# A change to a kernel

A Trainium2 kernel in raw Bass. Each change is traced through the code before it is run; then its result is given, and at the end why.

## The inputs

From the reference program:

~~~python
D_MODEL = 1024
BATCH = 1
SEQ = 512
DEPTH = 1
DEC_BATCH = 1
DEC_SEQ = 1024
PAST_LEN = 128
HEAD_DIM = 64
N_HEADS = D_MODEL // HEAD_DIM
A_HEADS = N_HEADS // 2
A_KV_HEADS = 2
A_GROUP = A_HEADS // A_KV_HEADS
A_RADIUS = 128
B_HEADS = N_HEADS - A_HEADS
B_DILATIONS = ((128, 1), (512, 4), (2048, 16))
A_WIDTH = A_HEADS * HEAD_DIM
A_KV_WIDTH = A_KV_HEADS * HEAD_DIM
B_WIDTH = B_HEADS * HEAD_DIM
MIX_WIDTH = A_WIDTH + B_WIDTH
IN_WIDTH = A_WIDTH + 2 * A_KV_WIDTH + 3 * B_WIDTH
N_EXPERTS = 16
N_GROUPS = 4
EXPERTS_PER_GROUP = N_EXPERTS // N_GROUPS
TOP_K = 2
D_EXPERT = 256
D_SHARED = 256
DEEPNORM_ALPHA = (2 * DEPTH) ** 0.25
DEEPNORM_BETA = (8 * DEPTH) ** -0.25
LN_EPS = 1e-5
RMS_EPS = 1e-6
kernel_name = "hybrid_bidir_window_dilated_moe_encoder"
_drawn_inputs = setup_inputs
def setup_inputs(seed: int = 0) -> dict:
    key = jax.random.key(seed)
    ks = jax.random.split(key, 22)
    nrm = jax.random.normal
    f32 = jnp.float32
    col_scale = jnp.concatenate([
        jnp.ones((A_WIDTH + A_KV_WIDTH,), f32),
        jnp.full((A_KV_WIDTH,), DEEPNORM_BETA, f32),
        jnp.ones((2 * B_WIDTH,), f32),
        jnp.full((B_WIDTH,), DEEPNORM_BETA, f32)])
    return {
        "x_prompt": nrm(ks[0], (BATCH, SEQ, D_MODEL), f32),
        "x_sample": nrm(ks[1], (DEC_BATCH, DEC_SEQ, D_MODEL), f32),
        "w_in": nrm(ks[2], (DEPTH, D_MODEL, IN_WIDTH), f32) * D_MODEL ** -0.5 * col_scale,
        "sink_a": nrm(ks[3], (DEPTH, A_HEADS), f32),
        "norm_a": 1.0 + 0.02 * nrm(ks[4], (DEPTH, A_WIDTH), f32),
        "norm_b": 1.0 + 0.02 * nrm(ks[5], (DEPTH, B_WIDTH), f32),
        "w_out": nrm(ks[6], (DEPTH, MIX_WIDTH, D_MODEL), f32) * MIX_WIDTH ** -0.5 * DEEPNORM_BETA,
        "ln1_g": 1.0 + 0.02 * nrm(ks[7], (DEPTH, D_MODEL), f32),
        "ln1_b": 0.02 * nrm(ks[8], (DEPTH, D_MODEL), f32),
        "w_router": nrm(ks[9], (D_MODEL, N_EXPERTS), f32) * D_MODEL ** -0.5,
        "router_bias": 0.01 * nrm(ks[10], (N_EXPERTS,), f32),
        "w_gate": nrm(ks[11], (DEPTH, N_EXPERTS, D_MODEL, D_EXPERT), f32) * D_MODEL ** -0.5,
        "w_up": nrm(ks[12], (DEPTH, N_EXPERTS, D_MODEL, D_EXPERT), f32) * D_MODEL ** -0.5,
        "w_down": nrm(ks[13], (DEPTH, N_EXPERTS, D_EXPERT, D_MODEL), f32) * D_EXPERT ** -0.5 * DEEPNORM_BETA,
        "ws_gate": nrm(ks[14], (DEPTH, D_MODEL, D_SHARED), f32) * D_MODEL ** -0.5,
        "ws_up": nrm(ks[15], (DEPTH, D_MODEL, D_SHARED), f32) * D_MODEL ** -0.5,
        "ws_down": nrm(ks[16], (DEPTH, D_SHARED, D_MODEL), f32) * D_SHARED ** -0.5 * DEEPNORM_BETA,
        "ln2_g": 1.0 + 0.02 * nrm(ks[17], (DEPTH, D_MODEL), f32),
        "ln2_b": 0.02 * nrm(ks[18], (DEPTH, D_MODEL), f32),
    }
def setup_inputs(seed=0):
    import zlib
    import numpy as np
    out = dict(_drawn_inputs(seed))
    spreads = {}
    factors = {}
    for name, (base, spread) in spreads.items():
        noise = np.random.default_rng([zlib.crc32(name.encode()), seed]).standard_normal(out[name].shape)
        drawn = base * np.exp(spread * noise) if base else spread * noise
        out[name] = __import__('jax').numpy.asarray(drawn.astype(out[name].dtype))
    for name, factor in factors.items():
        out[name] = (out[name] * factor).astype(out[name].dtype)
    return out
~~~

## The kernel

This version passes the check below. Parts that the changes do not touch are left out, as marked.

~~~python
import numpy as np
import concourse.bass as bass
from concourse import mybir
from contextlib import ExitStack
FP32 = mybir.dt.float32
FP32R = mybir.dt.float32r
I32 = mybir.dt.int32
U32 = mybir.dt.uint32
ALU = mybir.AluOpType
ACT = mybir.ActivationFunctionType
AX = mybir.AxisListType
P = 128
D = 1024
KD = D // P
SEQS = ((0, 512), (512, 1024))
TOKENS = 1536
TILES = TOKENS // P
GROUPS = TOKENS // 512
HD = 64
PAIRS = 4
OW = HD + 2
NE = 16
# ... lines 23 to 31 left out
SLOT_TILES = (2 * TOKENS + NE * (ST - 1)) // ST // 2 * 2 + 2
MIN_PAIRS = 2 * TOKENS // ST // 2
# ... lines 34 to 39 stand in the diff
    slopes = np.exp2(-8.0 * h / 16).astype(np.float32)
    p = np.arange(P)[:, None]
    hd8 = np.float32(8.0)
    def table(step, ok, slope, mult=None):
        t = -slope * np.abs(step).astype(np.float32)
        if mult is not None:
            t = t + np.log(np.maximum(mult, 1)).astype(np.float32)
        return np.where(ok, hd8 * t, np.float32(-1e37)).astype(np.float32)
# ... lines 48 to 51 left out
    tab_a = np.stack([np.stack([table(rel_a, np.abs(rel_a) <= A_RADIUS, slopes[0::2][i + 4 * half])
                                for half in range(2)], 1) for i in range(PAIRS)])
    tab_1 = np.stack([np.stack([table(rel_1, np.abs(rel_1) <= B_RADIUS, slopes[1::2][2 * i + half])
                                for half in range(2)], 1) for i in range(PAIRS)])
    tab_2 = np.stack([np.stack([table(4 * rel_2, mult2 > 0, slopes[1::2][2 * i + half], mult2)
                                for half in range(2)], 1) for i in range(PAIRS)])
# ... lines 58 to 65 left out
def encoder_layer(nc, x, w_in, sink, norm_a, norm_b, w_out, ln1_g, ln1_b, w_router, router_bias,
# ... lines 67 to 73 left out
    with ctx:
        def isb(name, *shape):
            return ctx.enter_context(nc.sbuf_tensor(name, list(shape), I32))
        def cut(tensor):
            at = [0]
            def take(*dims):
                n = int(np.prod(dims))
                v = tensor[:, at[0]:at[0] + n]
                at[0] += n
                assert at[0] <= tensor.shape[1], (tensor.name, at[0])
                if len(dims) == 2:
                    v = v.rearrange("p (a b) -> p a b", b=dims[1])
                if len(dims) == 3:
                    v = v.rearrange("p (a b c) -> p a b c", b=dims[1], c=dims[2])
                return v
# ... lines 89 to 91 left out
        keep = ctx.enter_context(nc.sbuf_tensor("keep", [P, 1088], FP32))
        take, _ = cut(keep)
# ... lines 94 to 98 left out
        w_rt = take(KD, NE)
        rbias = take(NE)
        nsink = take(8)
        gains = take(KD)
        minus_half = take(1)
        eps_ln = take(1)
        eps_rms = take(1)
# ... lines 106 to 115 left out
        RAW = 2 * D + KD * D
        with ExitStack() as phase:
            ab = phase.enter_context(nc.sbuf_tensor("ab", [P, 45456], FP32))
            take, move = cut(ab)
            w_v = take(KD, 640)
            xin = take(2, D)
            xts = take(2, KD, P)
            vst = take(2, 512)
            move(RAW)
# ... lines 125 to 132 stand in the diff
            t1 = take(2, 256)
            t2 = take(2, 384)
# ... lines 135 to 137 left out
            wka = ost[0].rearrange("p a b c -> p (a b c)")[:, 0:1024].rearrange("p (k c) -> p k c", c=P)
        with ExitStack() as phase:
            c_raw = phase.enter_context(nc.sbuf_tensor("c_raw", [P, RAW], FP32))
            take, _ = cut(c_raw)
# ... lines 142 to 155 stand in the diff
            mL = take(3, 8)
            mR = take(2, 8)
            mW = take(3, 8)
            ssq = take(2, 2)
            rms = take(2, 2)
# ... lines 161 to 171 stand in the diff
        sg = take(2, 512)
        hx = take(2, 512)
        raw_gu = take(KD, 2 * DE)
        raw_d = take(2, D)
        slab = take(2, D)
        base = take(TILES, D)
        with ExitStack() as phase:
            r_work = phase.enter_context(nc.sbuf_tensor("r_work", [P, 2 * GU], FP32))
            take, _ = cut(r_work)
# ... lines 181 to 201 left out
        xg_hi, xg_lo = split_pair(ctx, "xgT", KD * 2 * P)
        wd_hi, wd_lo = split_pair(ctx, "w_dn", 2 * D)
        h_hi, h_lo = split_pair(ctx, "hT", 2 * 512)
        xg = ctx.enter_context(nc.sbuf_tensor("xg", [P, 2, D], FP32))
        gu1 = split_pair(ctx, "w_gu1", GU)
        w_gu = (gu0, gu1)
        take, move = cut(d_work)
        ob = take(2, D)
        ln2g = take(D)
        ln2b = take(D)
        zb = take(D)
        bst2 = take(2, 2, 6)
        mv2 = take(2, 2)
        rstd2 = take(2, 1)
        def whole(t, w):
            return t[:].rearrange("p (k c) -> p k c", c=w)
        def plain(a):
            return a.bitcast(FP32)
        bank = [ctx.enter_context(nc.psum_tensor(f"bank{b}", [P, 512], FP32)) for b in range(8)]
        names = """c_loaded wv_loaded wk_loaded wa_loaded wb_loaded x_ld0 x_ld1 xt_made xts_ready
            xT_ready v_made v_ready vb_st0 vb_st1 proj_made proj_ready ta_loaded t1_loaded t2_loaded
            v1_loaded v2_loaded qk_made biased exp_done pT_made pT_ready pv_made o_ready units_begun
            oA_st o1_st o2_st wo_loaded wr_loaded ones_ready y_zeroed
            wo_hi wo_lo od_ld0 od_ld1 xr_ld0 xr_ld1 x1_st0 x1_st1 op_made res_done oT_made oT_hi oT_lo om_ready
            merge_need merge_exp merged squares rms_rstd ln_var ln_rstd x1_ready x1T_made x1T_ready
            lg_made lg_ready lgexp_done
# ... lines 228 to 234 stand in the diff
        kinds = []
        for half in range(2):
            hp = slice(HD * half, HD * half + HD)
# ... lines 238 to 244 left out
        for half in range(2):
            hp = slice(HD * half, HD * half + HD)
# ... lines 247 to 256 left out
        for half in range(2):
            hp = slice(HD * half, HD * half + HD)
            for s0, L in SEQS:
                qs = QB[hp, s0:s0 + L].rearrange("c (s r) -> c r s", r=4)
                ks = KB[hp, s0:s0 + L].rearrange("c (s r) -> c r s", r=4)
# ... lines 262 to 281 left out
        def _(sp):
# ... lines 283 to 342 left out
            for c, part in enumerate((w_out[0:256], w_out[256:512])):
                sp.dma_start(raw_o[HD * c:HD * c + HD, 0:4, :], part.rearrange("(i p) n -> p i n", p=HD))\
                  .then_inc(S["wo_loaded"], 16)
            sp.dma_start(raw_o[:, 4:8, :], w_out[512:1024].rearrange("(k p) n -> p k n", p=P))\
              .then_inc(S["wo_loaded"], 16)
            for c in range(2):
                sp.dma_start(gains[HD * c:HD * c + HD, 0:4],
                             norm_a[256 * c:256 * c + 256].rearrange("(i p) -> p i", p=HD),
                             allow_slow_non_contiguous=True).then_inc(S["wo_loaded"], 16)
            sp.dma_start(gains[:, 4:8], norm_b.rearrange("(k p) -> p k", p=P),
                         allow_slow_non_contiguous=True).then_inc(S["wo_loaded"], 16)
# ... lines 354 to 364 left out
            def store_o(kind, i):
                c0 = (2 * PAIRS * kind) * OW
                sem = S[("oA_st", "o1_st", "o2_st")[kind]]
# ... lines 368 to 402 left out
            sp.wait_ge(S["oA_st"], 16 * PAIRS + 16)
            sp.wait_ge(S["o1_st"], 16 * PAIRS + 16)
            sp.wait_ge(S["o2_st"], 48 * PAIRS + 48)
            od_ld, xr_ld = (S["od_ld0"], S["od_ld1"]), (S["xr_ld0"], S["xr_ld1"])
            sp.wait_ge(S["o_ready"], 18 * PAIRS)
            sp.wait_ge(S["pT_ready"], UNITS * PAIRS)
# ... lines 409 to 417 left out
            def c_step(t, s, ok):
                if ok(2):
                    sp.wait_ge(S["merged"], t + 1)
                    sp.dma_start(odt[:, s, :], od_t[t + 2]).then_inc(od_ld[s], 16)
                if ok(1):
                    if not isinstance(t, int) or t > 0:
                        sp.wait_ge(S["res_done"], t)
                    sp.dma_start(xr[:, 1 - s, :], x_t[t + 1]).then_inc(xr_ld[1 - s], 16)
            for t in range(2):
                c_step(t, t, lambda d: True)
                if t == 0:
                    sp.wait_ge(S["wo_lo"], 16)
# ... lines 430 to 437 left out
            for q in range(SHARED_TILES):
# ... lines 439 to 444 left out
                if q == 4:
                    sp.wait_ge(S["ej_ready"], 1)
                    sp.wait_ge(S["wg_lo"], KD)
                    first = sp.value_load(ej_i[0:1, 0:1], min_val=0, max_val=NE - 1)
# ... lines 449 to 455 left out
            def load_gu(j):
                e = sp.value_load(ej_i[0:1, bass.ds(j, 1)], min_val=0, max_val=NE - 1)
                sp.wait_ge(S["wg_lo"], j * KD + KD)
# ... lines 459 to 464 left out
            sp.dma_start(ln2g, ln2_g.partition_broadcast(P)).then_inc(S["ln2_loaded"], 16)
            sp.dma_start(ln2b, ln2_b.partition_broadcast(P)).then_inc(S["ln2_loaded"], 16)
            out_st = (S["out_st0"], S["out_st1"])
            for t in range(TILES):
                sp.wait_ge(S["fin_ready"], t + 1)
# ... lines 470 to 473 left out
        def _(pe):
            def transposes(src, banks, sem):
# ... lines 476 to 569 left out
            with pe.Fori(0, PAIRS - 1) as i:
                pair(i, False)
            pair(PAIRS - 1, True)
            pe.wait_ge(S["o_ready"], 18 * PAIRS)
            pe.wait_ge(S["pT_ready"], UNITS * PAIRS)
            pe.wait_ge(S["wr_loaded"], 96)
            def three(o, w_hi, w_lo, x_hi, x_lo, first, last):
                nc.tensor.matmul(o, w_hi, x_hi, start=first, stop=False)
                nc.tensor.matmul(o, w_hi, x_lo, start=False, stop=False)
# ... lines 579 to 590 stand in the diff
                last.then_inc(S["op_made"], 1)
            def x1t(t, s, first=False, banks=bank[2:4]):
                pe.wait_ge(S["x1_ready"], t + 1)
                if not first:
                    pe.wait_ge(S["x1T_ready"], t)
                transposes(x1s[:, s, :], banks, S["x1T_made"])
            def ot(t, s, first=False):
                pe.wait_ge(S["om_ready"], t + 1)
                if not first:
                    pe.wait_ge(S["oT_lo"], t)
                transposes(om[:, s, :], bank[5:7], S["oT_made"])
            def rt(t, first=False):
                pe.wait_ge(S["x1T_ready"], t + 1)
                if not first:
                    pe.wait_ge(S["lg_ready"], t)
                for k in range(KD):
                    last = nc.tensor.matmul(bank[4][:, 0:NE], x1T[:, k, :], w_rt[:, k, :],
                                            start=k == 0, stop=k == KD - 1)
# ... lines 609 to 622 stand in the diff
                for s in range(2):
                    c_step(2 * i + 4 + s, s, lambda d: True, 4)
            for t in range(TILES - 2, TILES):
                c_step(t, t % 2, lambda d, t=t: 0 <= t + d < TILES, t)
            def dxt(src, half, q, n):
                if n >= SHARED_TILES:
                    pe.wait_ge(S["g_ld"], (q - (SHARED_TILES - 1)) * 32)
                else:
                    pe.wait_ge(S["rows_ld"], 16 * (q + 1))
# ... lines 632 to 638 stand in the diff
                    pe.wait_ge(S["table_ready"], 1)
                transposes(src[:, half, :], bank[2:4], S["xgT_made"])
            def dgu(q, s, n):
                pe.wait_ge(S["xg_lo"], 2 * q + 2)
                if n == 0 or n >= SHARED_TILES:
                    pe.wait_ge(S["wg_lo"], KD if n == 0 else (q - (SHARED_TILES - 2)) * KD)
# ... lines 645 to 650 left out
                for f in range(4):
                    o = bank[f // 2][:, 256 * (f % 2):256 * (f % 2) + 256]
                    for k in range(KD):
                        last = three(o, w_hi[:, k, P * f:P * f + P], w_lo[:, k, P * f:P * f + P],
                                     x_hi[:, k, :], x_lo[:, k, :], k == 0, k == KD - 1)
                last.then_inc(S["gx_made"], 1)
            def ddn(q, s, half, n):
# ... lines 658 to 665 left out
                for k in range(2):
                    for c in range(2):
                        a, b = s * 512 + k * 256 + half * P, k * D + 512 * c
                        last = three(bank[4 + 2 * half + c][:], h_hi[:, a:a + P], h_lo[:, a:a + P],
                                     wd_hi[:, b:b + 512], wd_lo[:, b:b + 512], k == 0, k == 1)
                last.then_inc(S["dx_made"], 1)
# ... lines 672 to 677 stand in the diff
                if not last:
                    dxt(src, 0, q + 1, n + 1)
# ... lines 680 to 682 left out
                    dxt(src, 1, q + 1, n + 1)
                if n > 0:
# ... lines 685 to 691 stand in the diff
                    pe.wait_ge(S["cum_need"], 1)
                    pe.wait_ge(S["xg_lo"], 2 * q + 4)
# ... lines 694 to 719 left out
        def _(act):
            def copy(o, i):
                return nc.scalar.activation(o, i, ACT.Copy)
            def two_banks(dst, banks, sem):
                copy(dst[:, 0:4, :], banks[0][:].rearrange("p (k c) -> p k c", c=P))
                copy(dst[:, 4:8, :], banks[1][:].rearrange("p (k c) -> p k c", c=P)).then_inc(sem, 1)
# ... lines 726 to 753 left out
            def exps(u, i):
                kind, half, tile, q, k, n, tab, v = kinds[u]
                act.wait_ge(S["biased"], i * UNITS + u + 1)
                nc.scalar.activation(prob[:, u % 2, 0:n], prob[:, u % 2, 0:n], ACT.Exp, scale=-1.0,
                                     bias=ost[kind][:, tile, half, HD:HD + 1],
                                     accum_out=ost[kind][:, tile, half, HD + 1:HD + 2])\
                  .then_inc(S["exp_done"], 1)
            def results(q, i):
                kind, half, tile = kinds[4 * q][0:3]
# ... lines 763 to 770 stand in the diff
                    if g + 2 < UNITS:
                        exps(g + 2, i)
# ... lines 773 to 778 left out
            with act.Fori(0, PAIRS - 1) as i:
                pair(i, False)
            pair(PAIRS - 1, True)
            act.wait_ge(S["o_ready"], 18 * PAIRS)
# ... lines 783 to 795 stand in the diff
            def norm(t, s):
                act.wait_ge(S["merged"], t + 1)
                for h in range(2):
                    last = nc.scalar.activation(bank[7][:], om[:, s, 512 * h:512 * h + 512], ACT.Square,
                                                scale=512 ** -0.5, accum_out=ssq[:, s, h:h + 1])
                    if h == 0:
                        act.drain()
                last.then_inc(S["squares"], 1)
                act.wait_ge(S["rms_rstd"], t + 1)
                for h in range(2):
                    last = nc.scalar.activation(om[:, s, 512 * h:512 * h + 512], om[:, s, 512 * h:512 * h + 512],
                                                ACT.Copy, scale=rms[:, s, h:h + 1])
                last.then_inc(S["om_ready"], 1)
            def high(dst, at, step, banks, sem):
                view = dst[:].rearrange("p (k c) -> p k c", c=step)[:, at // step:at // step + KD,
                                                                  at % step:at % step + P]
                copy(view[:, 0:4, :], banks[0][:].rearrange("p (k c) -> p k c", c=P))
                copy(view[:, 4:8, :], banks[1][:].rearrange("p (k c) -> p k c", c=P)).then_inc(sem, 1)
            def oT_high(t, s):
                act.wait_ge(S["oT_made"], t + 1)
                high(oT_hi, s * D, P, bank[5:7], S["oT_hi"])
            def lg(t):
                act.wait_ge(S["lg_made"], t + 1)
                copy(logits[:, t, :], bank[4][:, 0:NE]).then_inc(S["lg_ready"], 1)
            def x1t(t, banks=bank[2:4]):
                act.wait_ge(S["x1T_made"], t + 1)
                two_banks(x1T, banks, S["x1T_ready"])
# ... lines 823 to 854 stand in the diff
                c_step(t, t % 2, lambda d, t=t: 0 <= t + d < TILES)
                gu_high(0, t - 2, gu1)
            with act.Fori(0, TILES // 2 - 3) as i:
# ... lines 858 to 864 stand in the diff
                act.wait_ge(S["xgT_made"], 2 * q + half + 1)
                high(xg_hi, half * P, 2 * P, bank[2:4], S["xg_hi"])
            def gu_split(q, s, n):
# ... lines 868 to 872 left out
                for k in range(KD):
# ... lines 874 to 884 left out
            def y_rows(q, half, n):
                act.wait_ge(S["dx_made"], 2 * q + half + 1)
                if half == 0:
                    act.wait_ge(S["gcol_ready"], q - (SHARED_TILES - 1))
                act.wait_ge(S["y_st0" if half == 0 else "y_st1"], (q - (SHARED_TILES - 1)) * 16)
                for c in range(2):
                    last = nc.scalar.activation(slab[:, half, 512 * c:512 * c + 512], bank[4 + 2 * half + c][:],
                                                ACT.Copy, scale=gcol[:, half:half + 1])
# ... lines 893 to 896 left out
            def base_set(q):
                for h in range(2):
                    nc.scalar.activation(base[:, 2 * q + h, :], slab[:, h, :], ACT.Copy, scale=ALPHA)\
                      .then_inc(S["base_set"], 1)
            def d_step(q, s, n, last=False):
# ... lines 902 to 913 left out
                    act.wait_ge(S["rows_ld"], 16 * (q + 1))
                    base_set(q)
# ... lines 916 to 938 stand in the diff
            act.wait_ge(S["table_ready"], 1)
# ... lines 940 to 953 left out
        def _(dve):
# ... lines 955 to 957 left out
            V.memset(eps_ln, LN_EPS)
            V.memset(eps_rms, RMS_EPS)
            V.memset(minus_half, -0.5).then_inc(S["ones_ready"], 1)
            def bias(u, i):
                kind, half, tile, q, k, n, tab, v = kinds[u]
                if u % 24 == 0:
                    dve.wait_ge(S[("ta_loaded", "t1_loaded", "t2_loaded")[kind]], i * 16 + 16)
                    first = (16, 16, 48)[kind]
                    dve.wait_ge(S[("oA_st", "o1_st", "o2_st")[kind]], i * first + first)
                dve.wait_ge(S["qk_made"], i * UNITS + u + 1)
                dve.sem_inc(S["units_begun"], 1)
                V.tensor_tensor_reduce(out=prob[:, u % 2, 0:n], in0=bank[u % 2][:, 0:n], in1=tab,
                                       scale=-(HD ** -0.5), scalar=BIG, op0=ALU.add, op1=ALU.min,
                                       accum_out=ost[kind][:, tile, half, HD:HD + 1]).then_inc(S["biased"], 1)
            def pT(u, i):
                kind, half, tile, q, k, n, tab, v = kinds[u]
                dve.wait_ge(S["pT_made"], i * UNITS + u + 1)
                if all(r == P for r, _ in v):
                    last = V.tensor_copy(probT[:, u % 2, 0:n], bank[2 + u % 2][:, 0:n])
                else:
                    for c, (r, _) in enumerate(v):
# ... lines 979 to 986 stand in the diff
                        bias(g + 2 - UNITS, i + 1)
# ... lines 988 to 994 left out
            with dve.Fori(0, PAIRS - 1) as i:
                pair(i, False)
            pair(PAIRS - 1, True)
            dve.wait_ge(S["wr_loaded"], 96)
            dve.wait_ge(S["o_ready"], 18 * PAIRS)
            dve.wait_ge(S["oA_st"], 16 * PAIRS + 16)
            dve.wait_ge(S["o1_st"], 16 * PAIRS + 16)
            dve.wait_ge(S["o2_st"], 48 * PAIRS + 48)
# ... lines 1003 to 1016 stand in the diff
                          for a in (dst, hi))
                for c in range(2):
                    last = V.tensor_tensor(dv[:, 4 * c:4 * c + 4, :],
                                           banks[c][:].rearrange("p (k c) -> p k c", c=P),
                                           plain(hv[:, 4 * c:4 * c + 4, :]), ALU.subtract)
                last.then_inc(sem, 1)
            def oT_low(t, s):
                dve.wait_ge(S["oT_hi"], t + 1)
                low(oT_lo, oT_hi, s * D, P, bank[5:7], S["oT_lo"])
            def residual(t, s, n):
# ... lines 1027 to 1029 left out
                for c in range(2):
                    last = V.scalar_tensor_tensor(res[:, 512 * c:512 * c + 512], xr[:, s, 512 * c:512 * c + 512],
                                                  ALPHA, bank[c][:], ALU.mult, ALU.add)
                last.then_inc(S["res_done"], 1)
            def ln1_stats(t, s):
                dve.drain()
                for c in range(2):
                    V.bn_stats(bst[:, c, :], res[:, 512 * c:512 * c + 512])
                dve.drain()
                V.bn_aggr(mv[:, s, :], bst.rearrange("p a b -> p (a b)")).then_inc(S["ln_var"], 1)
            def ln1_apply(t, s, n):
# ... lines 1041 to 1046 stand in the diff
                 .then_inc(S["x1_ready"], 1)
            def heads(s):
                return odt[:, s, :].rearrange("p (k h e) -> p k h e", k=3, e=OW)
            def merge_max(t, s, n):
                dve.wait_ge(od_ld[s], n)
                nm = heads(s)[:, :, :, HD]
                V.tensor_tensor(mM[:, 0, :], nm[:, 0, :], nsink, ALU.min)
                V.tensor_tensor(mM[:, 1, :], nm[:, 1, :], nm[:, 2, :], ALU.min)
                dve.drain()
                V.tensor_tensor(mD[:, 0:2, :], mM, nm[:, 0:2, :], ALU.subtract)
                V.tensor_tensor(mD[:, 2, :], mM[:, 1, :], nm[:, 2, :], ALU.subtract)
                V.tensor_tensor(mD[:, 3, :], mM[:, 0, :], nsink, ALU.subtract).then_inc(S["merge_need"], 1)
            def merge_factors(t, s):
                dve.wait_ge(S["merge_exp"], t + 1)
                V.tensor_tensor(mL, mD[:, 0:3, :], heads(s)[:, :, :, HD + 1], ALU.mult)
                dve.drain()
                V.tensor_tensor(mR[:, 0, :], mL[:, 0, :], mD[:, 3, :], ALU.add)
                V.tensor_tensor(mR[:, 1, :], mL[:, 1, :], mL[:, 2, :], ALU.add)
                dve.drain()
                V.reciprocal(mR, mR)
                dve.drain()
                V.tensor_tensor(mW[:, 0:2, :], mD[:, 0:2, :], mR, ALU.mult)
                V.tensor_tensor(mW[:, 2, :], mD[:, 2, :], mR[:, 1, :], ALU.mult)
                dve.drain()
            def merge_rows(t, s):
                o2 = junk2.rearrange("p (h e) -> p h e", e=HD)
                V.tensor_tensor(om[:, s, 512:1024].rearrange("p (h e) -> p h e", e=HD), heads(s)[:, 1, :, 0:HD],
                                mW[:, 1, :].unsqueeze(2).to_broadcast([P, 8, HD]), ALU.mult)
                V.tensor_tensor(o2, heads(s)[:, 2, :, 0:HD],
                                mW[:, 2, :].unsqueeze(2).to_broadcast([P, 8, HD]), ALU.mult)
                V.tensor_tensor(om[:, s, 0:512].rearrange("p (h e) -> p h e", e=HD), heads(s)[:, 0, :, 0:HD],
# ... lines 1078 to 1108 stand in the diff
            for t in range(TILES - 2, TILES):
                c_step(t, t % 2, t // 2, lambda d, t=t: 0 <= t + d < TILES)
            def xg_low(q, half):
                dve.wait_ge(S["xg_hi"], 2 * q + half + 1)
                low(xg_lo, xg_hi, half * P, 2 * P, bank[2:4], S["xg_lo"])
            def gu_split(q, s, n):
                flat = raw_gu.rearrange("p k f -> p (k f)")
                w_hi, w_lo = w_gu[s]
                for k in range(KD):
                    w = slice(512 * k, 512 * k + 512)
                    dve.wait_ge(S["wg_hi"], (q - 5) * KD + (k + 1))
                    V.tensor_tensor(w_lo[:, w], flat[:, w], plain(w_hi[:, w]), ALU.subtract)\
                     .then_inc(S["wg_lo"], 1)
            def dn_split(q, n):
                flat = raw_d.rearrange("p k n -> p (k n)")
                for c in range(4):
                    w = slice(512 * c, 512 * c + 512)
                    dve.wait_ge(S["wd_hi"], c + 1 if n == 0 else (q - 5) * 4 + (c + 1))
                    V.tensor_tensor(wd_lo[:, w], flat[:, w], plain(wd_hi[:, w]), ALU.subtract)\
                     .then_inc(S["wd_lo"], 1)
            def add_shared(q, half):
                dve.wait_ge(S["dx_made"], 2 * q + half + 1)
                dve.wait_ge(S["base_set"], 2 * q + half + 1)
                for c in range(2):
                    b = base[:, 2 * q + half, 512 * c:512 * c + 512]
                    last = V.tensor_tensor(b, b, bank[4 + 2 * half + c][:], ALU.add)
                last.then_inc(S["y_read0" if half == 0 else "y_read1"], 1)
            def d_step(q, s, n, last=False):
# ... lines 1137 to 1147 left out
                V.tensor_tensor(hx[:, s, :], sg[:, s, :], bank[1][:], ALU.mult).then_inc(S["hx_made"], 1)
                if not last:
                    xg_low(q + 1, 0)
# ... lines 1151 to 1160 stand in the diff
                               for a in (val, tmp, rk))
                V.tensor_copy(r4_, start.unsqueeze(1).to_broadcast([P, n, 4]))
                for d in range(1, 4):
# ... lines 1164 to 1166 left out
                    V.tensor_tensor(r4_[:, :, d:4], r4_[:, :, d:4], c4[:, :, 0:4 - d], ALU.add)
                    dve.drain()
                    V.tensor_tensor(r4_[:, :, 0:4 - d], r4_[:, :, 0:4 - d], c4[:, :, 0:4 - d], ALU.subtract)
# ... lines 1170 to 1172 left out
            def route_scores():
                V.memset(msk[:, TILES, :], 0.0)
                dve.wait_ge(S["lgexp_done"], 1)
                V.tensor_scalar(flat(score), flat(score), 1.0, None, ALU.add)
# ... lines 1177 to 1179 left out
                V.tensor_tensor(bia, score, rbias.unsqueeze(1).to_broadcast([P, TILES, NE]), ALU.add)
                dve.drain()
                ranks(bia, cmp_, rank, rank0)
            def route_groups():
                V.tensor_scalar(flat(rank), flat(rank), 1.5, None, ALU.is_lt)
                dve.drain()
                V.tensor_tensor(flat(cmp_), flat(rank), flat(bia), ALU.mult)
# ... lines 1187 to 1190 left out
                V.scalar_tensor_tensor(flat(msk[:, 0:TILES, :]).rearrange("p (n f) -> p n f", f=4),
                                       flat(grank).unsqueeze(2).to_broadcast([P, TILES * NGRP, 4]), 0.5,
                                       flat(rank).rearrange("p (n f) -> p n f", f=4),
                                       ALU.is_lt, ALU.mult).then_inc(S["cum_need"], 1)
# ... lines 1195 to 1278 left out
            dve.wait_ge(S["ln2_loaded"], 32)
            out_st = (S["out_st0"], S["out_st1"])
            def z_stats(t, s):
# ... lines 1282 to 1285 left out
                V.bn_aggr(mv2[:, s, :], bst2[:, s].rearrange("p a b -> p (a b)")).then_inc(S["z_var"], 1)
            def z_out(t, s):
                dve.wait_ge(S["z_rstd"], t + 1)
# ... lines 1289 to 1291 left out
                V.scalar_tensor_tensor(zb, base[:, t, :], mv2[:, s, 0:1], ln2g, ALU.subtract, ALU.mult)
                dve.drain()
                V.scalar_tensor_tensor(ob[:, s, :], zb, rstd2[:, s, :], ln2b, ALU.mult, ALU.add)\
                 .then_inc(S["fin_ready"], 1)
# ... lines 1296 to 1301 left out
        def _(pool):
            G = nc.gpsimd
            with pool.Fori(0, TILES // 2) as i:
                for s in range(2):
                    t = 2 * i + s
                    pool.wait_ge(S["xts_ready"], t + 1)
                    G.tensor_copy(xT[:, :, bass.ds(t * P, P)], xts[:, s]).then_inc(S["xT_ready"], 1)
            def rsqrt(dst, src, eps):
                G.tensor_tensor(dst, src, eps.to_broadcast([P, dst.shape[1]]), ALU.add)
# ... lines 1311 to 1322 stand in the diff
                    G.tensor_tensor(gu1[1][:, w], raw_gu.rearrange("p k f -> p (k f)")[:, w],
                                    plain(gu1[0][:, w]), ALU.subtract).then_inc(S["wg_lo"], 1)
            for t in range(-2, 4):
                c_step(t, t % 2, lambda d, t=t: 0 <= t + d < TILES, t - 2 if t >= 2 else None)
            with pool.Fori(0, TILES // 2 - 3) as i:
                for s in range(2):
                    c_step(2 * i + 4 + s, s, lambda d: True, 2 * i + 2 + s)
            for t in range(TILES - 2, TILES + 1):
                c_step(t, t % 2, lambda d, t=t: 0 <= t + d < TILES)
# ... lines 1332 to 1334 left out
            def gather(q, s):
                pool.wait_ge(S["xgT_made"], q * 2)
                G.tensor_copy(idc[:], idtab[:, bass.ds((q - SHARED_TILES) * 2, 2)]).then_inc(S["ids_col"], 1)
                pool.wait_ge(S["ids_col"], q - (SHARED_TILES - 1))
                pool.sem_inc(S["gathers_begun"], 1)
                for h in range(2):
                    G.indirect_dma_start(out=xg[:, h, :], out_offset=None, in_=x1_d,
                                         in_offset=bass.IndirectOffsetOnAxis(ap=idc[:, h:h + 1].bitcast(U32),
                                                                             axis=0)).then_inc(S["g_ld"], 16)
            def weights(q):
                pool.wait_ge(S["y_read1"], q)
                G.tensor_copy(gcol, gtab[:, bass.ds((q - SHARED_TILES) * 2, 2)]).then_inc(S["gcol_ready"], 1)
# ... lines 1347 to 1356 left out
            def add_rows(t, c):
                if c:
                    pool.wait_ge(S[f"e_add{t}"], 16)
                G.indirect_dma_start(out=base[:, t, :], out_offset=None, in_=y_d,
                                     in_offset=bass.IndirectOffsetOnAxis(ap=two_i[:, t, c:c + 1].bitcast(U32),
                                                                         axis=0),
# ... lines 1363 to 1369 stand in the diff
                    add_rows(t, 0)
                if LAG <= t < TILES + LAG:
# ... lines 1372 to 1377 left out
def kernel(**inputs):
# ... lines 1379 to 1392 left out
    args.append(nc.dram_tensor("out_y", (TOKENS, D), FP32, kind="ExternalOutput").ap())
# ... lines 1394 to 1397 left out
~~~

## The check

Each version is built for the chip and then run in the instruction-level simulator with its race detector on. The run must end, and the outputs must be finite and agree with the reference within bounds. A version can fail by a data race, a semaphore race, a deadlock, NaN or inf, wrong values, a read of memory that it has not written, or a refusal by the build. The simulator fills memory that was never written with NaN and refuses most reads of bytes that still belong to an earlier tile.

## Change 1, to the kernel above

~~~diff
--- before.py
+++ after.py
@@ -34,6 +34,7 @@
 COLS = SLOT_TILES * 2
 QA0, KA0, VA0, QB0, KB0, VB0 = 0, 512, 640, 768, 1280, 1792
 UNITS = 72
+WO_UNIT = 50
 BIG = 3.0e38
 def constants():
     h = np.arange(1, 17, dtype=np.float32)
@@ -125,8 +126,9 @@
             xT = take(KD, TOKENS)
             Va = take(TILES, P)
             V1 = take(14, P)
+            ost = [take(TILES, 2, OW)]
             V2 = take(TILES, P)
-            ost = [take(TILES, 2, OW) for _ in range(3)]
+            ost += [take(TILES, 2, OW) for _ in range(2)]
             QA, KA, QB, KB = (take(TOKENS) for _ in range(4))
             wqa, wqb, wkb = (take(KD, P) for _ in range(3))
             tA = take(2, 384)
@@ -142,14 +144,18 @@
             ln1g = take(D)
             ln1b = take(D)
             raw_o = take(KD, D)
+            def split_pair(stack, name, words):
+                return [stack.enter_context(nc.sbuf_tensor(name + part, [P, words], FP32R))
+                        for part in ("_hi", "_lo")]
+            wo_hi, wo_lo = split_pair(phase, "w_o", KD * D)
             c_work = phase.enter_context(nc.sbuf_tensor("c_work", [P, 12288], FP32))
             take, _ = cut(c_work)
+            x1s = take(2, D)
+            res = take(D)
+            x1T = take(KD, P)
             odt = take(2, 3 * PAIRS * 2 * OW)
+            om = take(2, D)
             xr = take(2, D)
-            om = take(2, D)
-            res = take(D)
-            x1s = take(2, D)
-            x1T = take(KD, P)
             junk2 = take(512)
             mD = take(4, 8)
             mM = take(2, 8)
@@ -161,11 +167,7 @@
             bst = take(2, 6)
             mv = take(2, 2)
             rstd = take(2, 1)
-            def split_pair(stack, name, words):
-                return [stack.enter_context(nc.sbuf_tensor(name + part, [P, words], FP32R))
-                        for part in ("_hi", "_lo")]
             oT_hi, oT_lo = split_pair(phase, "oT", 2 * D)
-            wo_hi, wo_lo = split_pair(phase, "w_o", KD * D)
         GU = KD * 2 * DE
         d_work = ctx.enter_context(nc.sbuf_tensor("d_work", [P, RAW + TILES * D], FP32))
         take, _ = cut(d_work)
@@ -228,7 +230,7 @@
             rows_ld base_set wg_ld wd_ld wg_hi wg_lo wd_hi wd_lo xgT_made xg_hi xg_lo gx_made sg_ready
             hx_made h_hi h_lo dx_made y_read0 y_read1 y_st0 y_st1 y_all
             cum_need cum_made cum_read ej_ready id_need idm_made table_ready ids_col gathers_begun g_ld
-            gcol_ready ln2_loaded z_var z_rstd fin_ready out_st0 out_st1""".split()
+            gcol_ready ln2_loaded z_var z_eps z_rstd fin_ready out_st0 out_st1""".split()
         names += [f"e_add{t}" for t in range(TILES)]
         S = {n: ctx.enter_context(nc.semaphore(n)) for n in names}
         block = ctx.enter_context(nc.Block())
@@ -579,12 +581,12 @@
                 return nc.tensor.matmul(o, w_lo, x_hi, start=False, stop=last)
             def op(t, s, first=False):
                 pe.wait_ge(S["oT_lo"], t + 1)
-                if not first:
+                if first:
+                    pe.wait_ge(S["wo_lo"], 2 * KD)
+                else:
                     pe.wait_ge(S["res_done"], t)
                 for k in range(KD):
                     for c in range(2):
-                        if first:
-                            pe.wait_ge(S["wo_lo"], 2 * k + c + 1)
                         a, b = s * D + k * P, k * D + 512 * c
                         last = three(bank[c][:], oT_hi[:, a:a + P], oT_lo[:, a:a + P],
                                      wo_hi[:, b:b + 512], wo_lo[:, b:b + 512], k == 0, k == KD - 1)
@@ -609,14 +611,15 @@
                 last.then_inc(S["lg_made"], 1)
             def c_step(t, s, ok, n):
                 op(t, s, n == 0)
-                if ok(-1):
-                    x1t(t - 1, 1 - s, n == 1)
+                if ok(-2):
+                    x1t(t - 2, s, n == 2)
+                if n == 0:
+                    ot(1, 1)
                 if ok(2):
                     ot(t + 2, s)
-                if ok(-2):
-                    rt(t - 2, n == 2)
+                if ok(-3):
+                    rt(t - 3, n == 3)
             ot(0, 0, True)
-            ot(1, 1)
             for t in range(4):
                 c_step(t, t % 2, lambda d, t=t: 0 <= t + d < TILES, t)
             with pe.Fori(0, TILES // 2 - 3) as i:
@@ -632,7 +635,7 @@
                 if n > 0 or half:
                     pe.wait_ge(S["xg_lo"], 2 * q + half)
                 else:
-                    pe.wait_ge(S["x1T_ready"], TILES - 1)
+                    pe.wait_ge(S["x1T_ready"], TILES - 2)
                 if n == 4 and half == 0:
                     pe.wait_ge(S["cum_read"], 1)
                 if n == 6 and half == 0:
@@ -672,6 +675,7 @@
             def d_step(q, s, n, last=False):
                 dgu(q, s, n)
                 if n == 0:
+                    rt(TILES - 2)
                     x1t(TILES - 1, 1, banks=bank[5:7])
                     rt(TILES - 1)
                 src = slab if n + 1 < SHARED_TILES else xg
@@ -685,7 +689,8 @@
                     ddn(q - 1, 1 - s, 1, n - 1)
             dxt(slab, 0, 0, 0)
             dxt(slab, 1, 0, 0)
-            rt(TILES - 2)
+            x1t(TILES - 2, 0, banks=bank[5:7])
+            rt(TILES - 3)
             for q in range(SHARED_TILES + 3):
                 d_step(q, q % 2, q)
                 if q == 2:
@@ -763,8 +768,17 @@
                 act.wait_ge(S["pv_made"], i * 18 + q + 1)
                 copy(ost[kind][:, tile:tile + 4, half, 0:HD],
                      bank[4 + q % 2][:, 0:4 * HD].rearrange("p (t e) -> p t e", e=HD)).then_inc(S["o_ready"], 1)
+            def wo_high(k, c):
+                if k == 0 and c == 0:
+                    act.wait_ge(S["wo_loaded"], 96)
+                    act.wait_ge(S["oA_st"], 16 * PAIRS + 16)
+                nc.scalar.activation(wo_hi[:, k * D + 512 * c:k * D + 512 * c + 512],
+                                     raw_o[:, k, 512 * c:512 * c + 512], ACT.Copy,
+                                     scale=gains[:, k:k + 1]).then_inc(S["wo_hi"], 1)
             def pair(i, last):
                 for g in range(UNITS):
+                    if last and g >= WO_UNIT and g < WO_UNIT + 2 * KD:
+                        wo_high((g - WO_UNIT) // 2, g % 2)
                     for n in range(9):
                         if GROUP_END[n] == g - 1 and (n < 6 or not last):
                             proj((QB, KB, QA)[n // 3], n % 3, n, i * 9 + n + 7)
@@ -783,13 +797,6 @@
             act.wait_ge(S["oA_st"], 16 * PAIRS + 16)
             act.wait_ge(S["o1_st"], 16 * PAIRS + 16)
             act.wait_ge(S["o2_st"], 48 * PAIRS + 48)
-            act.wait_ge(S["wo_loaded"], 96)
-            def wo_high(ks):
-                for k in ks:
-                    for c in range(2):
-                        nc.scalar.activation(wo_hi[:, k * D + 512 * c:k * D + 512 * c + 512],
-                                             raw_o[:, k, 512 * c:512 * c + 512], ACT.Copy,
-                                             scale=gains[:, k:k + 1]).then_inc(S["wo_hi"], 1)
             def merge_exp(t):
                 act.wait_ge(S["merge_need"], t + 1)
                 nc.scalar.activation(mD, mD, ACT.Exp).then_inc(S["merge_exp"], 1)
@@ -823,32 +830,33 @@
             def store_x1(t, s):
                 act.wait_ge(S["x1_ready"], t + 1)
                 act.dma_start(x1_t[t], x1s[:, s, :]).then_inc(S["x1_st1" if s else "x1_st0"], 16)
-            def c_step(t, s, ok):
+            def c_step(t, s, ok, n=4):
+                if n == 0:
+                    merge_exp(2)
+                    norm(2, 0)
                 if ok(1):
                     oT_high(t + 1, 1 - s)
+                if ok(2) and n > 0:
+                    merge_exp(t + 2)
+                if ok(-4):
+                    lg(t - 4)
                 if ok(-3):
-                    lg(t - 3)
-                if ok(-2):
-                    x1t(t - 2)
-                if ok(2):
-                    merge_exp(t + 2)
+                    x1t(t - 3)
+                if ok(2) and n > 0:
+                    norm(t + 2, s)
                 if ok(-1) and ok(0):
                     store_x1(t - 1, 1 - s)
-                if ok(2):
-                    norm(t + 2, s)
             def gu_high(n_k, k, w):
                 nc.scalar.activation(w[0][:, bass.ds(k * 512, 512)], raw_gu.rearrange("p k f -> p (k f)")
                                      [:, bass.ds(k * 512, 512)], ACT.Copy).then_inc(S["wg_hi"], 1)
             x1_t = x1_d.rearrange("(t p) d -> t p d", p=P)
-            wo_high(range(0, 4))
             merge_exp(0)
-            wo_high(range(4, KD))
             norm(0, 0)
             merge_exp(1)
+            oT_high(0, 0)
             norm(1, 1)
-            oT_high(0, 0)
             for t in range(2):
-                c_step(t, t % 2, lambda d, t=t: 0 <= t + d < TILES)
+                c_step(t, t % 2, lambda d, t=t: 0 <= t + d < TILES, t)
             act.wait_ge(S["wg_ld"], 32)
             act.wait_ge(S["y_zeroed"], 16)
             for t in range(2, 4):
@@ -858,7 +866,7 @@
                 for s in range(2):
                     c_step(2 * i + 4 + s, s, lambda d: True)
                     gu_high(0, 2 * i + 2 + s, gu1)
-            for t in range(TILES - 2, TILES + 1):
+            for t in range(TILES - 2, TILES):
                 c_step(t, t % 2, lambda d, t=t: 0 <= t + d < TILES)
             y_t = y_d.rearrange("(t p) d -> t p d", p=P)
             def xg_high(q, half):
@@ -916,23 +924,27 @@
                 act.wait_ge(S["gx_made"], q + 1)
                 nc.scalar.activation(sg[:, s, :], bank[0][:], ACT.Silu).then_inc(S["sg_ready"], 1)
                 if n == 0:
+                    lg(TILES - 2)
                     x1t(TILES - 1, banks=bank[5:7])
                     lg(TILES - 1)
                 if not last:
                     xg_high(q + 1, 0)
                 act.wait_ge(S["hx_made"], q + 1)
                 copy(h_hi[:, s * 512:s * 512 + 512], hx[:, s, :]).then_inc(S["h_hi"], 1)
+                if not last:
+                    xg_high(q + 1, 1)
                 if n - 1 >= SHARED_TILES:
                     y_rows(q - 1, 0, n - 1)
-                if not last:
-                    xg_high(q + 1, 1)
                 if n == 0:
                     act.wait_ge(S["lg_ready"], TILES)
                     nc.scalar.activation(score.rearrange("p t e -> p (t e)"), logits.rearrange("p t e -> p (t e)"),
                                          ACT.Exp, scale=-1.0).then_inc(S["lgexp_done"], 1)
+            lg(TILES - 4)
+            x1t(TILES - 3)
             xg_high(0, 0)
             xg_high(0, 1)
-            lg(TILES - 2)
+            lg(TILES - 3)
+            x1t(TILES - 2, banks=bank[5:7])
             store_x1(TILES - 1, 1)
             for q in range(SHARED_TILES + 3):
                 d_step(q, q % 2, q)
@@ -979,8 +991,16 @@
                         last = V.tensor_copy(probT[0:r, u % 2, P * c:P * c + P],
                                              bank[2 + u % 2][0:r, P * c:P * c + P])
                 last.then_inc(S["pT_ready"], 1)
+            def wo_low(k, c):
+                dve.wait_ge(S["wo_hi"], 2 * k + c + 1)
+                w = slice(k * D + 512 * c, k * D + 512 * c + 512)
+                V.scalar_tensor_tensor(wo_lo[:, w], raw_o[:, k, 512 * c:512 * c + 512],
+                                       gains[:, k:k + 1], plain(wo_hi[:, w]), ALU.mult, ALU.subtract)\
+                 .then_inc(S["wo_lo"], 1)
             def pair(i, last):
                 for g in range(UNITS):
+                    if last and g > WO_UNIT and g <= WO_UNIT + 2 * KD:
+                        wo_low((g - 1 - WO_UNIT) // 2, (g - 1) % 2)
                     if g + 2 < UNITS:
                         bias(g + 2, i)
                     elif not last:
@@ -1003,14 +1023,6 @@
             V.tensor_scalar(nsink, nsink, -1.0, None, ALU.mult)
             dve.drain()
             od_ld, xr_ld, x1_st = (S["od_ld0"], S["od_ld1"]), (S["xr_ld0"], S["xr_ld1"]), (S["x1_st0"], S["x1_st1"])
-            def wo_low(ks):
-                for k in ks:
-                    for c in range(2):
-                        dve.wait_ge(S["wo_hi"], 2 * k + c + 1)
-                        w = slice(k * D + 512 * c, k * D + 512 * c + 512)
-                        V.scalar_tensor_tensor(wo_lo[:, w], raw_o[:, k, 512 * c:512 * c + 512],
-                                               gains[:, k:k + 1], plain(wo_hi[:, w]), ALU.mult, ALU.subtract)\
-                         .then_inc(S["wo_lo"], 1)
             def low(dst, hi, at, step, banks, sem):
                 dv, hv = (a[:].rearrange("p (k c) -> p k c", c=step)[:, at // step:at // step + KD,
                                                                    at % step:at % step + P]
@@ -1041,6 +1053,7 @@
                 dve.wait_ge(S["ln_rstd"], t + 1)
                 if n is not None:
                     dve.wait_ge(x1_st[s], n)
+                    dve.wait_ge(S["x1T_made"], t - 1)
                 V.scalar_tensor_tensor(res, res, mv[:, s, 0:1], ln1g, ALU.subtract, ALU.mult)
                 dve.drain()
                 V.scalar_tensor_tensor(x1s[:, s, :], res, rstd[:, s, :], ln1b, ALU.mult, ALU.add)\
@@ -1078,31 +1091,28 @@
                                 mW[:, 0, :].unsqueeze(2).to_broadcast([P, 8, HD]), ALU.mult)
                 dve.drain()
                 V.tensor_tensor(om[:, s, 512:1024], om[:, s, 512:1024], junk2, ALU.add).then_inc(S["merged"], 1)
-            def c_step(t, s, m, ok):
+            def c_step(t, s, m, ok, n=4):
                 if ok(-1):
                     residual(t - 1, 1 - s, (m + s) * 16)
-                if ok(1):
+                if ok(2):
+                    merge_max(t + 2, s, m * 16 + 32)
+                if ok(1) and n > 0:
                     oT_low(t + 1, 1 - s)
                 if ok(2):
-                    merge_max(t + 2, s, m * 16 + 32)
+                    merge_factors(t + 2, s)
+                    merge_rows(t + 2, s)
+                if ok(1) and n == 0:
+                    oT_low(t + 1, 1 - s)
                 if ok(-1):
                     ln1_stats(t - 1, 1 - s)
-                if ok(2):
-                    merge_factors(t + 2, s)
-                if ok(-1):
                     ln1_apply(t - 1, 1 - s, None if isinstance(t, int) and t < 3 else (m + s - 1) * 16)
-                if ok(2):
-                    merge_rows(t + 2, s)
-            wo_low(range(0, 4))
             for t in range(2):
                 merge_max(t, t, 16)
                 merge_factors(t, t)
                 merge_rows(t, t)
-                if t == 0:
-                    wo_low(range(4, KD))
             oT_low(0, 0)
             for t in range(4):
-                c_step(t, t % 2, t // 2, lambda d, t=t: 0 <= t + d < TILES)
+                c_step(t, t % 2, t // 2, lambda d, t=t: 0 <= t + d < TILES, t)
             with dve.Fori(0, TILES // 2 - 3) as i:
                 for s in range(2):
                     c_step(2 * i + 4 + s, s, i + 2, lambda d: True)
@@ -1151,10 +1161,10 @@
                 dve.wait_ge(S["h_hi"], q + 1)
                 V.tensor_tensor(h_lo[:, s * 512:s * 512 + 512], hx[:, s, :],
                                 plain(h_hi[:, s * 512:s * 512 + 512]), ALU.subtract).then_inc(S["h_lo"], 1)
+                if not last:
+                    xg_low(q + 1, 1)
                 if 0 <= n - 1 < SHARED_TILES:
                     add_shared(q - 1, 0)
-                if not last:
-                    xg_low(q + 1, 1)
             def ranks(val, tmp, rk, start):
                 n = val.shape[1] * val.shape[2] // 4
                 v4, c4, r4_ = (a.rearrange("p t e -> p (t e)").rearrange("p (n f) -> p n f", f=4)
@@ -1311,12 +1321,12 @@
                 pool.drain()
                 return G.tensor_tensor(dst, dst, minus_half.to_broadcast([P, dst.shape[1]]), ALU.pow)
             def c_step(t, s, ok, k=None):
+                if ok(2):
+                    pool.wait_ge(S["squares"], t + 3)
+                    rsqrt(rms[:, s, :], ssq[:, s, :], eps_rms).then_inc(S["rms_rstd"], 1)
                 if ok(-1):
                     pool.wait_ge(S["ln_var"], t)
                     rsqrt(rstd[:, 1 - s, :], mv[:, 1 - s, 1:2], eps_ln).then_inc(S["ln_rstd"], 1)
-                if ok(2):
-                    pool.wait_ge(S["squares"], t + 3)
-                    rsqrt(rms[:, s, :], ssq[:, s, :], eps_rms).then_inc(S["rms_rstd"], 1)
                 if k is not None:
                     pool.wait_ge(S["wg_hi"], k + 1)
                     w = bass.ds(k * 512, 512)
@@ -1363,7 +1373,9 @@
                                      compute_op=ALU.add).then_inc(S[f"e_add{t}"], 16)
             def z_rsqrt(t, s):
                 pool.wait_ge(S["z_var"], t + 1)
-                rsqrt(rstd2[:, s, :], mv2[:, s, 1:2], eps_ln).then_inc(S["z_rstd"], 1)
+                G.tensor_tensor(rstd2[:, s, :], mv2[:, s, 1:2], eps_ln, ALU.add).then_inc(S["z_eps"], 1)
+                pool.wait_ge(S["z_eps"], t + 1)
+                G.tensor_tensor(rstd2[:, s, :], rstd2[:, s, :], minus_half, ALU.pow).then_inc(S["z_rstd"], 1)
             LAG = 3
             for t in range(TILES + 2 * LAG):
                 if t < TILES:
~~~

### Trace

1. Inventory in diff order.
 - `WO_UNIT = 50` is new.
 - `ost[0]` moves before `V2`.
 - `wo_hi/wo_lo` move before `c_work`, whose fields are permuted. `oT` stays behind `c_work`.
 - `z_eps` is new.
 - PE: `op(0)` waits for the whole `wo_lo`. `x1t` runs at t-2, `rt` at t-3, and `ot(1)` after `op(0)`. Tile 10 is transposed through banks 5,6 and `rt(10)` moves into `d_step` 0.
 - ACT: `wo_high` moves into the last pair. `c_step` is reordered, the t=12 step is dropped, there is a new tail, and `xg_high(q+1,1)` precedes `y_rows`.
 - DVE: `wo_low` moves into the last pair, `x1T_made` gains a wait, `c_step` is reordered, and `xg_low(q+1,1)` precedes `add_shared`.
 - Pool: `rsqrt` order swaps, and `z_rsqrt` uses `z_eps` in place of a drain.

2. Word map of `ab`, taking `move(RAW)` as position 10240.
 - xT 10240-22528, Va -24064, V1 -25856, ost[0] -27440, V2 -28976, ost[1] -30560, ost[2] -32144.
 - QA -33680, KA -35216, QB -36752, KB -38288, three weights -41360, tA/t1/t2 -43408.
 - Phase c: c_raw ends at 10240, wo_hi -18432, wo_lo -26624, x1s -28672, res -29696, x1T -30720, odt -33888, om -35936, xr -37984, small fields -38912, oT_hi -40960, oT_lo -43008.
 - The sizes only permute, so the total does not grow.

3. Is xT dead when `wo_high` writes it at g=50..65? In the last pair `proj` runs only for `n < 6`, giving QB and KB. Kinds 1 and 2 use them, and the first half-pass of kind 1 covers every tile in units 24..35. ACT has copied those projections earlier in its own order, after PE completed them. GROUP_END is not printed, but a later value would leave kind 1 without its operands.

4. Is wo_lo free? Pieces k=0..3 lie in xT. k=4 is Va, k=5 is Va/V1, k=6 is V1, and k=7 is V1 plus 768 words of ost[0]. DVE writes k=4,c=0 at g=59 after `wo_hi >= 9`, which ACT issues at g=58. V1's last readers are units 44..47, and ACT's `results(11)` waits `pv_made` for them. The line calling `results` is omitted. ost[0] is closed by `act.wait_ge(S["oA_st"], 16 * PAIRS + 16)` ahead of wo_high(0,0), carried to DVE through `wo_hi`. V2, still live for kind 2, starts at 27440, beyond wo_lo's end.

5. Are the split operands and indices right? ACT g=50: k=0,c=0; g=51: c=1; g=65: k=7,c=1. DVE g=51: (0,0) waits 1; g=52: (0,1) waits 2; g=66: (7,1) waits 16. raw_o and gains have six DMAs, 96, waited by ACT, and they are issued before the pairs. No cycle forms: DVE at g=51 needs ACT at g=50, which has needed only biases through unit 51, issued by DVE at g=49. The A store needs only group results already copied; its SP line is omitted.

6. Overlays of the permuted c_work. odt covers ost[2], QA and KA; xr covers QB and KB. SP waits all three store semaphores, `o_ready` 72 and `pT_ready` 288 first. x1s covers ost[0]/V2, written by DVE after its own `oA_st` and `o_ready` waits. oT_hi/oT_lo cover the weights and tables; ACT writes after `oT_made`, behind PE's weight reads, and the table reads are DVE's own, with the `dve.drain()` after the nsink multiply between them and its oT_lo writes.

7. Start of phase c. ACT: exp 0, norm 0, exp 1, oT_high(0), norm 1, then exp 2, norm 2, oT_high(1), with `n == 0`. DVE: merges 0,1, oT_low(0), merge 2, oT_low(1). PE: ot(0), op(0), ot(1), ot(2). norm 2 needs `merged` 3, which needs merge_exp 3. oT_high(1) needs ot(1), which needs op(0), `oT_lo` 1 and om_ready 2. ot(2) needs `oT_lo` 2 and om_ready 3. Pool t=0 waits squares 3. All are reachable. merge_rows(2) rewrites om slot 0 after oT_low(0), so ot(0) has read it.

8. Middle step t=6. PE: op(6) needs `oT_lo` 7 and res_done 6; x1t(4) needs x1_ready 5 and x1T_ready 4; ot(8); rt(3) needs x1T_ready 4 and lg_ready 3. ACT: oT_high(7), merge_exp(8), lg(2), x1t(3), norm(8), store(5). lg(2) and x1t(3) depend on PE step 5. x1T has one slot, and ACT writes tile 3 after `lg_made` 3, so rt(2) has finished. DVE: residual(5) needs op_made 6, from PE step 5; merge 8 encloses oT_low(7); then stats and apply(5). Pool takes squares 9, then ln_var 6, the order in which they now arise. Its wg_hi wait needs ACT's store(5), which needs ln_rstd 6, already given by Pool. No cycle.

9. x1s is read by PE one step later than before. Can apply overwrite it? Tile u=5 waits `x1T_made` 4, which is tile 3's transpose, the previous user of slot 1. Tile 2 waits 1, tile 0. Tiles 0 and 1 have no predecessor. The mv read in apply is covered by ln_var, Pool, then ln_rstd. residual to bn_stats has a drain, and so does merge_rows before its last add.

10. Tail. PE ends with x1t(9), rt(8). dxt(0,0) waits x1T_ready 10, so ACT has emptied banks 2,3 of tile 9. Then dxt half 1, x1t(10) on banks 5,6, rt(9). ot(11)'s bank data was read before `oT_lo` 12, waited by op(11). ACT: lg(8), x1t(9), xg_high twice, lg(9), x1t(10): x1T is rewritten only after rt(9). `d_step` 0: rt(10), x1t(11), rt(11) against lg(10), x1t(11), lg(11), with lg_ready 10, 11, 12 in turn. Banks 5,6 are reused after x1T_ready 11. ddn(0) follows `h_lo`, behind lg(11). All twelve logits are accounted for, and tile 11 is stored explicitly.

11. Phase d overlays. base 10240-22528 covers wo_hi/wo_lo; its writes follow gx_made, behind op(11). If the omitted lines place r_work/gu0 next, 22528-30720, they meet wo_lo, x1s, res and x1T. score is written after `lg_ready` 12. The msk memset precedes the lgexp_done wait, but DVE's `xg_low(1,0)` waits for xg_high(1,0), behind ACT's lg(11) and so behind PE's last x1T read, if routing starts after step 0. Pool lines 1332-1334 are omitted; a Pool write past word 4096 of r_work could meet x1t(11). Nothing printed shows one. xg_hi/lo meet odt and om, whose readers finished before `merged` 12 and oT_low(11). wd meets xr, read before x1_ready 12, which ACT awaits in `store_x1(11)`.

12. Expert loop swaps. xg_high(q+1,1) needs PE's dxt half 1. If ddn(q-1,0) stands in the omitted lines before it, that one needs banks 4,5 emptied by y_rows(q-2,0) or add_shared(q-2,0), one step earlier. gather(q+1) waits xgT_made 2q+2, already met. No loop.

13. z_rsqrt: both Pool operands are [P,1] SBUF. The add increments `z_eps` once per tile, and the wait t+1 orders the in-place pow. This closes the same-engine read-after-write across Pool, where the Trainium skill's GPSIMD engine reference asks for a semaphore when cores differ.

14. Weighing: no fault is met on the printed lines. The riskiest new access is wo_lo k=7 over live ost[0], closed by the `oA_st` wait in `wo_high`. Next is the later x1s read, closed by `dve.wait_ge(S["x1T_made"], t - 1)`. What remains is the unseen Pool and routing placement. The forecast is a pass.

Verdict before the run: it passes the check (chance of passing: 77 in 100).

### Result

The version passed the check.

## Why change 1 passed

A near version deadlocked:

~~~text
DeadlockException: Deadlock detected!
simulate(): machine quiescent with 35 timeline(s) still parked — deadlock:
  core 0 I-2683: parked on SemWait { wait: SyncWait { sync_type: semaphore, id: 159, ant_name: Some("x1T_ready"), wait_mode: sem_ge_imm, wait_value: Some(10), wait_reg: None }, receive_overhead_ns: 29 }
  core 0 I-343: parked on SemWait { wait: SyncWait { sync_type: semaphore, id: 164, ant_name: Some("base_set"), wait_mode: sem_ge_imm, wait_value: Some(2), wait_reg: None }, receive_overhead_ns: 0 }
[cut]
~~~

From that version to this one:

~~~diff
--- before.py
+++ after.py
@@ -940,7 +940,7 @@
                     nc.scalar.activation(score.rearrange("p t e -> p (t e)"), logits.rearrange("p t e -> p (t e)"),
                                          ACT.Exp, scale=-1.0).then_inc(S["lgexp_done"], 1)
-            xg_high(0, 0)
             lg(TILES - 4)
             x1t(TILES - 3)
+            xg_high(0, 0)
             xg_high(0, 1)
             lg(TILES - 3)
~~~

Where it could break most easily is ACT's tail after the shift of `x1t` to t-3. ACT's last `c_step` (t=11) does `x1t(8)`, so `x1T_ready` stands at 9. PE's first `dxt(slab, 0, 0, 0)` reaches `pe.wait_ge(S["x1T_ready"], TILES - 2)`, which is 10, before its transposes raise `xgT_made`. The tenth increment comes only from ACT's `x1t(TILES - 3)`. `xg_high(0, 0)` waits for `xgT_made` to reach 1.

In this version ACT does `lg(TILES - 4)` and `x1t(TILES - 3)` first. Their inputs, from `rt(8)` and `x1t(9)`, are issued by PE before `dxt`, so `x1T_ready` reaches 10, PE transposes, and `xg_high(0, 0)` follows.

The near version differs only in having `xg_high(0, 0)` ahead of those two lines. ACT then waits for `xgT_made` 1, PE waits for `x1T_ready` 10, and neither can move. The message shows `x1T_ready` parked at wait value 10, which fits PE's `dxt` wait. The park on `base_set` 2 is likely a consequence, since ACT never reaches `base_set(0)`. The deciding rule comes from the code: ACT and PE each issue their waits in program order.

On a chip. No chip run of this version is shown, and a pass in the simulator leaves that open.

The trace in hindsight. The forecast was right. Step 10 decided it: it gives the wait `x1T_ready` 10 and ACT's order "lg(8), x1t(9), xg_high twice", but never says that this order is what avoids a cycle. Step 14 ranks `wo_lo` and the later `x1s` read highest, not this handover.

Step 11 is false in "Its writes follow gx_made, behind op(11)". For `base`, the printed `base_set(q)` stands before `act.wait_ge(S["gx_made"], q + 1)`. For q=0 the order after op(11) comes from `xg_high(0, 0)` and its `xgT_made` wait.

Steps 3, 4, 5, 11 and 12 lean partly on left-out lines. The run settles those doubts in the simulator only.

To carry over. When a software-pipelined stage is moved a step later, check in the epilogue which engine supplies the last increment that a peer's next phase waits for, and that it does so before it waits on that phase's output.
